# A change to a kernel

A Trainium2 kernel in raw Bass. Each change is traced through the code before it is run; then its result is given, and at the end why.

## The inputs

From the reference program:

~~~python
D_MODEL = 1024
BATCH = 1
SEQ = 512
DEPTH = 1
CHUNK = 64
HEAD_DIM = 64
N_HEADS_FOX = 8
N_HEADS_CHUNK = 8
WIDTH_FOX = N_HEADS_FOX * HEAD_DIM
WIDTH_CHUNK = N_HEADS_CHUNK * HEAD_DIM
LEFT_CHUNKS = 8
BAND_CHUNKS = LEFT_CHUNKS + 1
REL_CLIP = 128
Q_BLOCK = 128
D_FF = 2816
CONV_WIDTH = 3
LN_EPS = 1e-5
N_MOD = 6
PROJ_SIZES = (WIDTH_FOX, WIDTH_FOX, WIDTH_FOX, N_HEADS_FOX,
              WIDTH_CHUNK, WIDTH_CHUNK, WIDTH_CHUNK, D_MODEL, D_MODEL)
PROJ_COLS = sum(PROJ_SIZES)
DEPTH_2 = 2
N_MIXERS = 2
N_META = 16
N_HEADS = 16
QK_NOPE_DIM = 64
QK_ROPE_DIM = 32
QK_HEAD_DIM = QK_NOPE_DIM + QK_ROPE_DIM
V_HEAD_DIM = 64
Q_LORA_RANK = 384
KV_LORA_RANK = 256
ROPE_THETA = 10000.0
POOL_WINDOWS = (2, 4, 8, 16)
N_POOL_GROUPS = len(POOL_WINDOWS)
POOL_GROUP_DIM = D_MODEL // N_POOL_GROUPS
NORM_EPS = 1e-6
N_MLA_LAYERS = len(range(0, DEPTH_2, N_MIXERS))
N_POOL_LAYERS = DEPTH_2 - N_MLA_LAYERS
_drawn_inputs = setup_inputs
def setup_inputs(seed=0):
    out = dict(first_inputs(seed))
    for name, value in second_inputs(seed + 1).items():
        if name != "x":
            out[name + "_2"] = value
    return out
def setup_inputs(seed=0):
    import zlib
    import numpy as np
    out = dict(_drawn_inputs(seed))
    spreads = {}
    factors = {'rel_bias': 2.98, 'conv_b': 5.038, 'b_ada': 2.886, 'ffn_conv_b_2': 5.217}
    for name, (base, spread) in spreads.items():
        noise = np.random.default_rng([zlib.crc32(name.encode()), seed]).standard_normal(out[name].shape)
        drawn = base * np.exp(spread * noise) if base else spread * noise
        out[name] = __import__('jax').numpy.asarray(drawn.astype(out[name].dtype))
    for name, factor in factors.items():
        out[name] = (out[name] * factor).astype(out[name].dtype)
    return out
~~~

## The kernel

This version passes the check below. Parts that the changes do not touch are left out, as marked.

~~~python
from contextlib import ExitStack
import concourse.bass as bass
from concourse import mybir
P = 128
D = 1024
KD = D // P
S1 = 512
META = 16
S2 = S1 + META
H1 = 8
H2 = 16
FF = 2816
KF = FF // P
QB = 128
RQ, RKV = 384, 256
NOPE, ROPE = 64, 32
# ... lines 17 to 29 left out
ds = bass.ds
STAGES = [
# ... lines 32 to 43 left out
BATCH = {
# ... lines 45 to 52 left out
NB = {name: b for name, b, _ in STAGES}
FULL0, FREE0, _f, _u = {}, {}, 0, [0, 0, 0, 0]
def tiles_in(name, k, before=None):
# ... lines 56 to 61 left out
FREE_END = list(_u)
# ... lines 63 to 69 left out
ATT = {
# ... lines 71 to 90 left out
def program(nc, xT, meta, stream, ada, vecs, consts, rel, rope, yT):
    with ExitStack() as ctx:
        def sb(name, cols, dt=F32):
            return ctx.enter_context(nc.sbuf_tensor(name, [P, cols], dt))
        def region(*tensors):
            with ExitStack() as over:
                return [over.enter_context(nc.sbuf_tensor(n, [P, c], dt)) for n, c, dt in tensors]
        def sem(name):
            return ctx.enter_context(nc.semaphore(name))
# ... lines 100 to 104 left out
        work = sb("work", 4 * S2)
        RS = sb("RS", S2)
# ... lines 107 to 110 left out
        ones = sb("ones", P)
# ... lines 112 to 117 left out
        (m_out,) = region(("m_out", KD * S2, F32))
# ... lines 119 to 145 left out
        PS = ctx.enter_context(nc.psum_tensor("PS", [P, 4, 2 * 512], F32))
        w_in = [sem(f"w_in{i}") for i in range(RING)]
        w_hi_ok, w_lo_ok, w_used = sem("w_hi_ok"), sem("w_lo_ok"), sem("w_used")
        full = sem("full")
        free = [sem(f"free{i}") for i in range(4)]
        x_in, cst_in, set_up = sem("x_in"), sem("cst_in"), sem("set_up")
        ada_in = [sem(f"ada_in{i}") for i in range(4)]
        ada_used, ada_mm, cond_ok = sem("ada_used"), sem("ada_mm"), sem("cond_ok")
# ... lines 154 to 159 stand in the diff
        dve, act, pool = sem("dve_step"), sem("act_step"), sem("pool_step")
        f_z, f_e, f_ln, f_ok = sem("f_z"), sem("f_e"), sem("f_ln"), sem("f_ok")
        q_ok, v_ok = sem("q_ok"), sem("v_ok")
        tab_in, zero_ok, kr_ok, rope_hi = sem("tab_in"), sem("zero_ok"), sem("kr_ok"), sem("rope_hi")
        rope_lo = sem("rope_lo")
        stg_hi, stg_lo, rel_in, rel_ok = sem("stg_hi"), sem("stg_lo"), sem("rel_in"), sem("rel_ok")
        s_full, nmax_ok, p_ok, d_ok = sem("s_full"), sem("nmax_ok"), sem("p_ok"), sem("d_ok")
        pt_full, pt_hi, pt_lo, pv_done = sem("pt_full"), sem("pt_hi"), sem("pt_lo"), sem("pv_done")
        o_hi, o_lo = sem("o_hi"), sem("o_lo")
        g_ok, a_ok, m_ok, mh_ok, ml_ok = sem("g_ok"), sem("a_ok"), sem("m_ok"), sem("mh_ok"), sem("ml_ok")
        y_ok, c_ok, s_ok, mid_ok, midh_ok, midl_ok = (
            sem(s) for s in ("y_ok", "c_ok", "s_ok", "mid_ok", "midh_ok", "midl_ok"))
        out_done = sem("out_done")
        def x1(k):
            return X[:, k * S2 + META:(k + 1) * S2]
        def ht(t, k, n=S1):
            return t[:, k * S2:k * S2 + n]
        def v1(name, i):
            c = VEC[name]
            if isinstance(i, int):
                return vec[:, c + i:c + i + 1]
            return vec[:, ds(i + c, 1)]
# ... lines 182 to 188 left out
        def psum2(k):
            return PS[:, k, COL2:COL2 + S2]
        def psumT(k, T):
            return psum1(k) if T == S1 else psum2(k)
        def wait_tile(eng, name, bi, i, g=0):
            n, end, _ = BATCH[name][bi]
            if i == n - 1:
                eng.wait_ge(w_used, g * NB[name] + (BLK0[name] + end + 1 + RING))
            else:
                per = sum(x[0] - 1 for x in BATCH[name])
                own = sum(x[0] - 1 for x in BATCH[name][:bi])
                eng.wait_ge(full, g * per + (FULL0[name] + own + i + 1))
        def wait_out(eng, name, bi, i, g=0):
            eng.wait_ge(free[(BATCH[name][bi][2] + i) % 4], free_before(name, bi, i, g) + 2)
        def out_sem(name, bi, i):
            return free[(BATCH[name][bi][2] + i) % 4]
        class Chain:
            def __init__(self, eng, s):
                self.eng, self.s, self.base, self.k, self.g, self.per = eng, s, 0, 0, None, 0
            def done(self, ins):
                ins.then_inc(self.s, 1)
                self.k += 1
            def wait(self):
                n = self.base + self.k
                self.eng.wait_ge(self.s, n if self.g is None else self.g * self.per + n)
# ... lines 214 to 218 left out
        def over_pairs(eng, pairs, U, step, chain=None, per=0):
# ... lines 220 to 308 left out
        def _(pe):
            cnt_ = {"sq": 0, "norm": 0}
# ... lines 311 to 313 left out
            def spans(T):
                return [(0, S1, 0)] if T == S1 else [(0, HALF2, COL2), (HALF2, S2, COL2)]
            def mm3(out, w_h, w_l, x_h, x_l, cuts, start, stop):
                last = None
                for i, (w, x) in enumerate(((w_l, x_h), (w_h, x_l), (w_h, x_h))):
                    for a, b, c0 in cuts:
                        last = pe.matmul(out[:, c0 + a:c0 + b], w, x[:, a:b], start=start and i == 0,
# ... lines 321 to 324 left out
            def batch(name, bi, g, n, blocks, tiles, kks, cols, x, T, h_ready=None, w_tile=None):
                done = 0
                for bi_, b in enumerate(blocks):
# ... lines 328 to 330 left out
                    for m in range(tiles):
                        if bi_ == 0:
                            begin(name, bi, m, g)
                        for k in range(kk):
# ... lines 335 to 338 left out
                            last = mm3(PS[:, m, :], wtile(w_hi, slot, k, m, cols), wtile(w_lo, slot, k, m, cols),
# ... lines 340 to 345 left out
            def norm(n, T, ready, mean, src, four=0):
                if mean:
                    first = 3 if four else 0
                    for k in range(first, n):
                        if four and k == first:
                            pe.wait_ge(x4_ok, four)
                        elif ready is not None:
                            pe.wait_ge(ready[0], ready[1] + k + 1)
                        x = ht(m_out, 0) if four and k == first else src(k)
                        for a, b, c0 in spans(T):
                            last = pe.matmul(PS[:, 1, c0 + a:c0 + b], ones[:, :], x[:, a:b],
                                             start=k == first, stop=k == n - 1)
                    last.then_inc(n_mean, 1)
                if cnt_["norm"]:
                    pe.wait_ge(n_rs, cnt_["norm"])
                cnt_["norm"] += 1
                for k in range(n):
                    cnt_["sq"] += 1
                    pe.wait_ge(n_sq, cnt_["sq"])
                    for a, b, c0 in spans(T):
                        last = pe.matmul(PS[:, 0, c0 + a:c0 + b], ones[:, :], ht(work, k % (4 if mean else 2), T)[:, a:b],
                                         start=k == 0, stop=k == n - 1)
                    last.then_inc(n_sq_used, 1)
            def hx(T):
                return lambda k: (ht(H_hi, k, T), ht(H_lo, k, T))
            def attention(kind):
                tiles, keys, T, pairs, c0, u0, p0 = ATT[kind]
# ... lines 373 to 410 left out
                def turn_over(p, w):
# ... lines 412 to 416 left out
                    for j in range(i + 1):
                        k0, kn = keys[j]
                        o = 512 * (w % 2) + j * qn
                        last = pe.transpose(PS[0:kn, 2, o:o + qn], pb[0:qn, k0:k0 + kn], ident[0:qn, 0:qn])
                    last.then_inc(pt_full, 1)
                def outputs(p, par, late):
# ... lines 423 to 427 left out
                    for j in range(n):
# ... lines 429 to 437 left out
                        for n_, (l, r) in enumerate(((vl, sh), (vh, sl), (vh, sh))):
                            last = pe.matmul(
# ... lines 440 to 442 left out
                    last.then_inc(pv_done, 1)
# ... lines 444 to 471 left out
            def ada_turn(c):
                pe.wait_ge(ada_used, c * KD + (KD + 4))
                for m in range(KD):
                    last = pe.matmul(PS[:, 3, 512 + m:513 + m], ada_acc[:, m * P:(m + 1) * P], ones[:, 0:1],
                                     start=True, stop=True, skip_group_check=True)
                last.then_inc(ada_mm, 1)
# ... lines 478 to 483 left out
            with pe.Fori(0, 2) as g:
                for b in range(4):
                    slot = (BLK0["v"] + b) % RING
                    pe.wait_ge(w_lo_ok, g * 4 + (BLK0["v"] + b + 1 + RING))
                    for t in range(4):
                        if b == 0:
                            begin("v", 0, t, g)
                        for k in range(2):
# ... lines 492 to 494 left out
                            for j, (l, r) in enumerate(((H_lo, w_hi), (H_hi, w_lo), (H_hi, w_hi))):
                                last = pe.matmul(PS[:, t, 0:512], l[:, hs], r[:, wr],
                                                 start=kt == 0 and j == 0, stop=kt == 7 and j == 2)
                        if b == 3 and t < 3:
                            last.then_inc(full, 1)
                    last.then_inc(w_used, 1)
            for k in range(4):
                pe.wait_ge(free[k], FREE0["merge"][k] + 1)
# ... lines 503 to 521 left out
            def ffn(up, down, T, h0, mid0):
                with pe.Fori(0, 11) as g:
                    batch(up, 0, g, g * 4 + BLK0[up], range(4), 4, 2, 4, hx(T), T, h0)
                pe.wait_ge(midl_ok, mid0 + KF + 1)
                with pe.Fori(0, 2) as g:
                    batch(down, 0, g, g * 12 + BLK0[down], range(12), 4, DOWN_ROWS, 4,
                          lambda k: (ht(mid_hi, k, T), ht(mid_lo, k, T)), T)
            def norm_after(nxt, n, T, ready, mean, src, four=0):
# ... lines 530 to 535 stand in the diff
            norm_after("dqkv", KD, S1, (x_ok, 16), True, x1, 2)
            norm(KD, S2, None, False, None)
            batch("dqkv", 0, 0, BLK0["dqkv"], range(4), 4, 2, 4, hx(S2), S2, 16)
            batch("dqkv", 1, 0, BLK0["dqkv"], range(4, 6), 2, 4, 2, hx(S2), S2)
            norm_after("uq", 3, S2, None, False, None)
            norm(2, S2, None, False, None)
            pe.wait_ge(n_rs, cnt_["norm"])
            cx = lambda o: (lambda k: (ht(c_hi, o + k, S2), ht(c_lo, o + k, S2)))
            with pe.Fori(0, 2) as g:
                for b in range(4):
                    slot = (BLK0["uq"] + b) % RING
                    pe.wait_ge(w_lo_ok, g * 4 + (BLK0["uq"] + b + 1 + RING))
                    for j in range(2):
                        m = (2 * b + j) % 4
                        begin("uq", b, j, g)
                        for k in range(3):
                            pe.wait_ge(h_ok, 24 + k + 1)
                            xh, xl = cx(0)(k)
                            last = mm3(PS[:, m, :], wtile(w_hi, slot, k, j, 2), wtile(w_lo, slot, k, j, 2),
                                       xh, xl, spans(S2), k == 0, k == 2)
                        last.then_inc(full if j == 0 else w_used, 1)
            pe.wait_ge(h_ok, 29)
            for b in range(2):
                slot = (BLK0["uk"] + b) % RING
                pe.wait_ge(w_lo_ok, BLK0["uk"] + b + 1 + RING)
                for m in range(4):
                    begin("uk", b, m, 0)
                    for k in range(2):
                        xh, xl = cx(3)(k)
                        last = mm3(PS[:, m, :], wtile(w_hi, slot, k, m), wtile(w_lo, slot, k, m),
                                   xh, xl, spans(S2), k == 0, k == 1)
                    if m < 3:
                        last.then_inc(full, 1)
                last.then_inc(w_used, 1)
            for b in range(2):
                slot = (BLK0["uv"] + b) % RING
                pe.wait_ge(w_lo_ok, BLK0["uv"] + b + 1 + RING)
                for t in range(5):
                    begin("uv", b, t, 0)
                    t0 = KEYS2[t][0]
                    for k in range(2):
                        wr = slice(slot * BLK + k * 512, slot * BLK + k * 512 + 512)
                        cs = slice((3 + k) * S2 + t0, (3 + k) * S2 + t0 + P)
                        for j, (l, r) in enumerate(((c_lo, w_hi), (c_hi, w_lo), (c_hi, w_hi))):
                            last = pe.matmul(PS[:, t % 4, 0:512], l[:, cs], r[:, wr],
                                             start=k == 0 and j == 0, stop=k == 1 and j == 2)
                    if t < 4:
                        last.then_inc(full, 1)
                last.then_inc(w_used, 1)
            for k in range(4):
                pe.wait_ge(free[k], FREE0["wo"][k] + 1)
            attention("mla")["run"]()
            pe.wait_ge(o_lo, 16 + 1)
# ... lines 589 to 598 stand in the diff
                pe.wait_ge(w_lo_ok, BLK0["pool"] + b + 1 + RING)
                for m in range(4):
                    begin("pool", b, m, 0)
                    grp = m // 2
                    for k in range(2):
                        kt = (2 * b + grp) * 2 + k
                        pe.wait_ge(h_ok, 37 + kt + 1)
                        xh, xl = hx(S2)(kt)
                        last = mm3(PS[:, m, :], wtile(w_hi, slot, grp * 2 + k, m % 2, 2),
                                   wtile(w_lo, slot, grp * 2 + k, m % 2, 2), xh, xl, spans(S2), k == 0, k == 1)
# ... lines 609 to 620 stand in the diff
            def lower(n, slot):
                gp.wait_ge(w_hi_ok, n + 1)
                o = slice(slot * BLK, (slot + 1) * BLK)
                gp.tensor_tensor(w_lo[:, o], w_raw[:, o], w_hi[:, o].bitcast(F32), ALU.subtract)\
                  .then_inc(w_lo_ok, 1)
# ... lines 626 to 651 left out
            lower_blocks(BLK0["merge"] + RING, BLK0["wo"] + RING)
            gp.wait_ge(w_lo_ok, BLK0["wo"] + 2 * RING)
            for par, r in ((0, slice(64, 96)), (1, slice(32, 64))):
                gp.wait_ge(rope_hi, par + 1)
                gp.tensor_tensor(k2_lo[r, par * S2:(par + 1) * S2], kr[r, :],
                                 k2_hi[r, par * S2:(par + 1) * S2].bitcast(F32), ALU.subtract)\
                  .then_inc(rope_lo, 1)
            gp.wait_ge(rope_lo, 2)
            split_heads("mla")
# ... lines 661 to 667 stand in the diff
                act_.preload_act_table_set("natural_log_exp_and_others")
            def copy(out, in_, scale=1.0):
                return act_.activation(out, in_, ACT.Copy, scale=scale)
# ... lines 671 to 678 stand in the diff
                copy(w_hi[:, o], w_raw[:, o]).then_inc(w_hi_ok, 1)
            def stage(name, g=0, take=None):
                b = RING
                for bi, (_, end, _) in enumerate(BATCH[name]):
                    while b < end + RING:
                        upper(name, b, g)
                        b += 1
                    if take is not None:
                        take(bi)
                while b < NB[name] + RING:
                    upper(name, b, g)
                    b += 1
            def loop(name, turns, take=None, per=0):
                with act_.Fori(0, turns) as g:
                    chain.turn(g, per)
                    stage(name, g, None if take is None else lambda bi: take(g, bi))
                chain.end(turns)
            def norm(n, T, eps, src, ready, mean=False):
                if cnt_["t"]:
                    act_.wait_ge(h_ok, cnt_["t"])
                bufs = 4 if mean else 2
                for k in range(n):
                    if mean:
                        cnt_["xc"] += 1
                        act_.wait_ge(n_xc, cnt_["xc"])
                    else:
                        ready(k)
                    if k >= bufs:
# ... lines 707 to 712 stand in the diff
                                scale=1.0 / (n * P)).then_inc(n_ln, 1)
                act_.wait_ge(n_ln, cnt_["ln"])
                act_.activation(ht(work, 3, T), ht(work, 2, T), ACT.Exp, scale=-0.5).then_inc(n_r0, 1)
            def affine(gain, bias, n0):
# ... lines 717 to 722 stand in the diff
                    act_.wait_ge(t_ok, cnt_["t"])
                    copy(hi(k), ht(work, k % 2, T)).then_inc(t_hi, 1)
            def attention(kind):
                tiles, keys, T, pairs, c0, u0, p0 = ATT[kind]
# ... lines 727 to 730 left out
                def load_rel(p, par):
                    act_.dma_start(rel_raw[:, par * 256:(par + 1) * 256],
                                   rel[ds(p * 2 + par, 1)].rearrange("h p c -> p (h c)")).then_inc(rel_in, 16)
                def stage_head(p, par, j):
# ... lines 735 to 737 left out
                    if name == "v" and not (isinstance(p, int) and p0 + p + par == 0):
                        act_.wait_ge(pv_done, p * 4 + (4 * p0 + 2 * par))
                    copy(head_part(kind, name, par, 1), head_raw(kind, name, p, par)).then_inc(stg_hi, 1)
# ... lines 741 to 747 left out
                def weights(p, w):
# ... lines 749 to 758 left out
                    copy(dst[:, :].rearrange("p (j t) -> p j t", t=T)[:, 0:nj, q0:q0 + qn],
                         PS[:, 2, po:po + nj * qn].rearrange("p (j t) -> p j t", t=qn)).then_inc(pt_hi, 1)
                def take_out(p):
                    act_.wait_ge(pv_done, p * 4 + (4 * p0 + 6))
                    if mla:
                        copy(OK_hi[:, ds(p * S2 + SHIFT, S2)], PS[:, 3, 256:256 + S2]).then_inc(o_hi, 1)
                    else:
                        o = 8 if kind == "chunk" else 0
                        copy(O_split[:, ds(p * S1 + (o * S1 + SHIFT), S1)], PS[:, 3, 256:256 + S1]).then_inc(o_hi, 1)
                def stage(p, par, i):
                    if i < ns:
                        if kind == "chunk" and i == 0:
                            load_rel(p, par)
                        stage_head(p, par, i)
                def run(before=None, after=None):
                    def step(p, t, first, last):
# ... lines 775 to 782 left out
                        if par == 0:
                            stage(p, 1, i)
                        elif not last:
                            stage(p + 1, 0, i)
                        elif after is not None:
                            after["stage"](0, 0, i)
                        if t == 2 and not first:
                            take_out(p - 1)
                        elif t == 2 and before is not None:
                            before["last_out"]()
                    if before is None:
                        act_.wait_ge(pv_done, 4 * p0 + 2)
                        for i in range(ns):
                            stage(0, 0, i)
                    over_pairs(act_, pairs, U, step)
                    if after is None:
                        last_weights()
                        last_out()
                def last_weights():
                    weights(pairs - 1, U - 1)
# ... lines 803 to 809 stand in the diff
                        wait_tile(act_, up, 0, m, g)
                        c = layer * 8 * KF + 4 * m
                        act_.activation(ht(work, m, T), psumT(m, T), ACT.Identity,
                                        bias=v1("conv", g * 16 + (c + 3)), scale=v1("conv", g * 16 + (c + 2)))\
                            .then_inc(y_ok, 1)
                    for j in range(2):
                        wait_out(act_, up, 0, 2 * j, g)
                        act_.activation(ht(work, 2 * j, T), ht(work, 2 * j, T), ACT.Silu).then_inc(s_ok, 1)
                    for j in range(2):
                        act_.wait_ge(mid_ok, g * 2 + (mid0 + j + 1))
# ... lines 820 to 826 stand in the diff
            for b in range(RING):
                upper("forget", b)
            norm(KD, S1, 0, lambda k: ht(XC, k), None, True)
            split(KD, S1, lambda k: ht(H_hi, k))
            def take_forget(_):
                act_.wait_ge(f_z, 1)
                chain.done(act_.activation(work[0:8, 3 * S2:3 * S2 + S1], work[0:8, 3 * S2:3 * S2 + S1],
                                           ACT.Exp, scale=-1.0))
                chain.wait()
                act_.activation(work[0:8, 3 * S2:3 * S2 + S1], work[0:8, 3 * S2:3 * S2 + S1],
                                ACT.Ln, bias=1.0).then_inc(f_ln, 1)
            stage("forget", 0, take_forget)
            loop("qk", 4)
            loop("v", 2)
            act_.wait_ge(zero_ok, 4)
            for k in range(4):
                act_.wait_ge(free[k], FREE0["merge"][k] + 1)
# ... lines 844 to 846 left out
            def take_merge(g, bi):
                for m in range(4):
                    if bi in (0, 2):
# ... lines 850 to 854 left out
                        act_.activation(gate[:, m * S1:(m + 1) * S1], psum1(m), ACT.Sigmoid)\
                            .then_inc(out_sem("merge", bi, m), 1)
                    if bi == 3:
                        act_.wait_ge(a_ok, g * 4 + (4 + m + 1))
                        copy(mg_hi[:, ds((g * 4 + m) * S1, S1)], acc[:, m * S1:(m + 1) * S1]).then_inc(mh_ok, 1)
            loop("merge", 2, take_merge)
            log_and_exp()
            loop("out", 2)
            norm(KD, S1, 0, x1, None, True)
# ... lines 864 to 870 stand in the diff
            act_.dma_start(cos_t[:, :], rope[0]).then_inc(tab_in, 16)
            act_.dma_start(sin_t[:, :], rope[1]).then_inc(tab_in, 16)
            act_.wait_ge(x_in, 32)
            x2 = lambda k: ht(X, k, S2)
# ... lines 875 to 877 left out
            stage("dqkv")
# ... lines 879 to 883 left out
            def take_uq(g, bi):
                for j in range(2):
                    m = BATCH["uq"][bi][2] + j
                    wait_tile(act_, "uq", bi, j, g)
                    act_.activation(Q2[:, ds((g * 8 + (2 * bi + j)) * S2, S2)], psum2(m), ACT.Copy,
                                    scale=(NOPE + ROPE) ** -0.5).then_inc(q_ok, 1)
            loop("uq", 2, take_uq)
            def take_uk(bi):
                for m in range(4):
                    wait_tile(act_, "uk", bi, m)
                    copy(ht(K2, 4 * bi + m, S2), psum2(m)).then_inc(out_sem("uk", bi, m), 1)
            stage("uk", 0, take_uk)
            stage("uv")
            for k in range(4):
                act_.wait_ge(free[k], FREE0["wo"][k] + 1)
            act_.wait_ge(zero_ok, 8)
            act_.wait_ge(kr_ok, 2)
            for par, r in ((0, slice(64, 96)), (1, slice(32, 64))):
# ... lines 902 to 935 stand in the diff
            chain = Chain(v, dve)
            for k in range(4):
                v.sem_inc(free[k], 1)
            v.sem_inc(ada_used, 4)
# ... lines 940 to 944 left out
            def loop(turns, per, body):
                with v.Fori(0, turns) as g:
                    chain.turn(g, per)
                    body(g)
                chain.end(turns)
            def less_mean(n, T, src, xc):
                cnt_["mean"] += 1
                v.wait_ge(n_mean, cnt_["mean"])
                for k in range(n):
                    v.scalar_tensor_tensor(xc(k), psumT(1, T), -1.0 / (n * P), src(k), ALU.mult, ALU.add)\
                        .then_inc(n_xc, 1)
            def norm(n, T, eps, src=None, xc=None):
                if xc is not None:
                    less_mean(n, T, src, xc)
                cnt_["r0"] += 1
                a, b, r0 = ht(work, 0, T), ht(work, 1, T), ht(work, 3, T)
                rs = RS[:, 0:T]
                v.wait_ge(n_ln, cnt_["r0"])
                chain.done(v.tensor_scalar(b, psumT(0, T), 1.0 / (n * P), eps, ALU.mult, ALU.add))
                v.wait_ge(n_r0, cnt_["r0"])
                chain.done(v.scalar_tensor_tensor(a, r0, -0.5, r0, ALU.mult, ALU.mult))
                chain.wait()
                chain.done(v.tensor_tensor(a, a, b, ALU.mult))
                chain.wait()
                v.scalar_tensor_tensor(rs, a, 1.5, r0, ALU.add, ALU.mult).then_inc(n_rs, 1)
                v.wait_ge(n_rs, cnt_["r0"])
            def split(n, T, make, hi, lo):
                for k in range(n + 1):
                    if k < n:
                        if k >= 2:
                            v.wait_ge(h_ok, cnt_["hi"])
                        make(k, ht(work, k % 2, T)).then_inc(t_ok, 1)
                    if k:
                        cnt_["hi"] += 1
                        v.wait_ge(t_hi, cnt_["hi"])
                        v.tensor_tensor(lo(k - 1), ht(work, (k - 1) % 2, T), hi(k - 1).bitcast(F32), ALU.subtract)\
                            .then_inc(h_ok, 1)
            v.memset(ones[:, :], 1.0).then_inc(set_up, 1)
            v.memset(F_bf[:, :], 0.0).then_inc(set_up, 1)
            v.wait_ge(cst_in, 48)
            for t, src in ((ident_bf, ident[:, :]), (causal_bf, work[:, 0:P]), (chunk_bf, work[:, P:2 * P]),
                           (ident_r, ident[:, :])):
                v.tensor_copy(t[:, :], src).then_inc(set_up, 1)
# ... lines 988 to 991 left out
            def ada_part(c, g=None, k0=0, k1=KD):
                for k in range(k0, k1):
# ... lines 994 to 999 left out
                    else:
                        v.wait_ge(ada_used, off(n + 4, 8))
                        ins = v.scalar_tensor_tensor(ada_acc[:, :], w, cond[:, k:k + 1], ada_acc[:, :],
                                                     ALU.mult, ALU.add)
                    ins.then_inc(ada_used, 1)
            def ada_out(c, part):
# ... lines 1006 to 1013 left out
                chain.wait()
# ... lines 1015 to 1024 left out
            def modulated(src, scale, shift):
                def make(k, out):
                    chain.done(v.tensor_tensor(out, src(k), RS[:, 0:S1], ALU.mult))
                    chain.wait()
# ... lines 1029 to 1031 left out
            chain.wait()
# ... lines 1033 to 1036 left out
            v.tensor_scalar(fa, PS[0:8, 0, 0:S1], vec[0:8, VEC["b_f"]:VEC["b_f"] + 1], None, ALU.add)\
                .then_inc(free[0], 1)
# ... lines 1039 to 1078 left out
            def attention(kind):
                tiles, keys, T, pairs, c0, u0, p0 = ATT[kind]
# ... lines 1081 to 1168 left out
            def take_merge(g):
                v.wait_ge(ml_ok, g * 4 + 4)
                for bi in (1, 3):
                    for m in range(4):
# ... lines 1173 to 1175 left out
                        v.tensor_tensor(am if bi == 1 else gm, psum1(m), gm, ALU.mult)\
                            .then_inc(out_sem("merge", bi, m), 1)
                        if bi == 3:
                            wait_out(v, "merge", 3, m, g)
                            v.tensor_tensor(am, am, gm, ALU.add).then_inc(a_ok, 1)
                for m in range(4):
                    v.wait_ge(mh_ok, g * 4 + (m + 1))
                    o = (g * 4 + m) * S1
                    v.tensor_tensor(mg_lo[:, ds(o, S1)], acc[:, m * S1:(m + 1) * S1],
                                    mg_hi[:, ds(o, S1)].bitcast(F32), ALU.subtract).then_inc(ml_ok, 1)
            loop(2, 0, take_merge)
            def residual(name, part, x0):
                def body(g):
                    for m in range(4):
                        wait_tile(v, name, 0, m, g)
                        w = ht(work, m, S1)
                        v.tensor_scalar(w, psum1(m), modp[:, g * 4 + (part * 8 + m):g * 4 + (part * 8 + m) + 1], None, ALU.mult)\
                            .then_inc(free[m], 1)
                        wait_out(v, name, 0, m, g)
                        x = x1(g * 4 + m)
                        v.scalar_tensor_tensor(x, x, ALPHA, w, ALU.mult, ALU.add).then_inc(x_ok, 1)
# ... lines 1197 to 1201 left out
                chain.wait()
                v.tensor_tensor(s0, s0, s1, ALU.add).then_inc(x4_ok, 1)
                body(1)
            def scaled_x():
                for k in range(KD):
                    v.tensor_tensor(x1(k), x1(k), RS[:, 0:S1], ALU.mult).then_inc(xr_ok, 1)
            def ffn(up, T, layer, y0, mid0):
                def body(g):
                    for j in range(2):
                        for tap in range(2):
                            for m in (2 * j, 2 * j + 1):
                                if tap == 0:
                                    v.wait_ge(y_ok, g * 4 + (y0 + m + 1))
                                elif m == 2 * j:
                                    chain.wait()
                                y, u = ht(work, m, T), psumT(m, T)
                                s = 1 + tap
                                w = v1("conv", g * 16 + (layer * 8 * KF + 4 * m + 1 - tap))
                                ins = v.scalar_tensor_tensor(y[:, s:], u[:, :T - s], w, y[:, s:], ALU.mult, ALU.add)
                                chain.done(ins) if tap == 0 else ins.then_inc(free[m], 1)
                    for j in range(2):
                        v.wait_ge(s_ok, g * 2 + (mid0 + j + 1))
                        wait_out(v, up, 0, 2 * j + 1, g)
                        y = ht(work, 2 * j + 1, T)
                        v.tensor_tensor(y, ht(work, 2 * j, T), y, ALU.mult).then_inc(mid_ok, 1)
                    for j in range(2):
                        v.wait_ge(midh_ok, g * 2 + (mid0 + j + 1))
                        o = (g * 2 + j) * S2
                        v.tensor_tensor(mid_lo[:, ds(o, T)], ht(work, 2 * j + 1, T),
                                        mid_hi[:, ds(o, T)].bitcast(F32), ALU.subtract).then_inc(midl_ok, 1)
                loop(11, 4, body)
# ... lines 1233 to 1237 left out
            ffn("up_a", S1, 0, 0, 0)
            residual("down_a", 5, 16)
            norm(KD, S1, LN_EPS, x1, x1)
            scaled_x()
            x2 = lambda k: ht(X, k, S2)
            h2, l2 = (lambda k: ht(H_hi, k, S2)), (lambda k: ht(H_lo, k, S2))
# ... lines 1244 to 1249 stand in the diff
                    if k >= 2:
                        v.wait_ge(x_ok, x0 + k - 1)
                    chain.done(v.scalar_tensor_tensor(w, ht(m_out, k, S2), v1(gain, i0 + k), RS[:, :],
                                                      ALU.mult, ALU.mult))
                    chain.wait()
                    v.tensor_tensor(x2(k), x2(k), w, ALU.add).then_inc(x_ok, 1)
# ... lines 1256 to 1259 left out
            for bi, m, dst in [(0, i, ht(Q2, i, S2)) for i in range(4)] + [(1, 0, ht(Q2, 4, S2)), (1, 1, kr[:, :])]:
                wait_tile(v, "dqkv", bi, m)
                v.tensor_copy(dst, psum2(m)).then_inc(out_sem("dqkv", bi, m), 1)
# ... lines 1263 to 1265 left out
            for r in (slice(32, 64), slice(64, 96)):
                w = ht(K2, 0, S2)[r, :]
                chain.done(v.stream_shuffle(w, kr[r, :], swap))
                chain.wait()
                chain.done(v.tensor_tensor(w, w, sin_t[r, :], ALU.mult))
                chain.done(v.tensor_tensor(kr[r, :], kr[r, :], cos_t[r, :], ALU.mult))
                chain.wait()
                v.tensor_tensor(kr[r, :], kr[r, :], w, ALU.add).then_inc(kr_ok, 1)
# ... lines 1274 to 1281 left out
            def take_uq(g):
                s = (NOPE + ROPE) ** -0.5
                for bi in range(4):
                    for j in range(2):
# ... lines 1286 to 1288 left out
                        w = ht(work, j, S2)[r, :]
                        chain.wait()
                        v.wait_ge(q_ok, g * 8 + (2 * bi + j + 1))
                        chain.done(v.scalar_tensor_tensor(q, PS[r, m, COL2:COL2 + S2], s, cos_t[r, :], ALU.mult,
                                                          ALU.mult))
                        v.stream_shuffle(w, PS[r, m, COL2:COL2 + S2], swap).then_inc(out_sem("uq", bi, j), 1)
                        wait_out(v, "uq", bi, j, g)
                        chain.done(v.scalar_tensor_tensor(w, w, s, sin_t[r, :], ALU.mult, ALU.mult))
                        chain.wait()
                        chain.done(v.tensor_tensor(q, q, w, ALU.add))
            v.wait_ge(h_ok, cnt_["hi"])
            loop(2, 24, take_uq)
            chain.wait()
            for bi in range(2):
                for t in range(5):
                    wait_tile(v, "uv", bi, t)
                    o = t * D + bi * 512
                    v.tensor_copy(v_raw2[:, o:o + 512], PS[:, t % 4, 0:512]).then_inc(out_sem("uv", bi, t), 1)
# ... lines 1307 to 1317 stand in the diff
            def pooled(k, out):
                w = POOLS[k // 2]
                a = ht(pool_a, k % 2, S2)
                chain.done(v.scalar_tensor_tensor(a, x2(k), v1("mix_pre", KD + k), RS[:, :], ALU.mult, ALU.mult))
                s, step = a, 1
                bufs = [ht(pool_s, 0, S2), ht(pool_s, 1, S2)]
                while step < w:
                    chain.wait()
                    n = bufs.pop(0)
                    chain.done(v.tensor_copy(n[:, 0:step], s[:, 0:step]))
                    chain.done(v.tensor_tensor(n[:, step:], s[:, step:], s[:, :S2 - step], ALU.add))
                    if s is not a:
# ... lines 1330 to 1332 left out
                chain.wait()
                i = VEC["cnt"] + 16 * (k // 2)
                small_ = pool_c[:, 0:16]
                chain.done(v.tensor_tensor(small_, s[:, 0:16], vec[:, i:i + 16], ALU.mult))
                chain.done(v.scalar_tensor_tensor(out[:, 16:], s[:, 16:], 1.0 / w, a[:, 16:], ALU.mult,
                                                  ALU.subtract))
# ... lines 1339 to 1349 stand in the diff
    return a.reshape(-1, P, a.shape[-1])
def columns(a):
    return a.reshape(-1, P).T
def weight_stream(np, w):
# ... lines 1354 to 1359 left out
    def cut(m, c0, width, kk=2):
        m = rows(m[:, c0:c0 + width])
# ... lines 1362 to 1374 left out
    def ffn(up, down):
        a, b = (up[:, i * FF:(i + 1) * FF].reshape(D, KF, P) for i in range(2))
        both = np.stack([a, b], 2).reshape(D, 2 * FF)
        for g in range(11):
            cut(both, 512 * g, 512)
        for g in range(2):
            m, k = rows(down[:, 512 * g:512 * (g + 1)]), 0
            for n in DOWN_ROWS:
                put(m[k:k + n])
                k += n
# ... lines 1385 to 1419 left out
    for name, src in (("mix_pre", "norm_mix_pre_2"), ("mix_post", "norm_mix_post_2"),
                      ("ffn_pre", "norm_ffn_pre_2"), ("ffn_post", "norm_ffn_post_2"),
                      ("q_norm", "mla_q_norm_2"), ("kv_norm", "mla_kv_norm_2"), ("pool_scale", "pool_scale_2")):
# ... lines 1423 to 1465 left out
~~~

## The check

Each version is built for the chip and then run in the instruction-level simulator with its race detector on. The run must end, and the outputs must be finite and agree with the reference within bounds. A version can fail by a data race, a semaphore race, a deadlock, NaN or inf, wrong values, a read of memory that it has not written, or a refusal by the build. The simulator fills memory that was never written with NaN and refuses most reads of bytes that still belong to an earlier tile.

## Change 1, to the kernel above

~~~diff
--- before.py
+++ after.py
@@ -154,6 +154,7 @@
         n_mean, n_xc, n_sq, n_sq_used, n_ln, n_r0, n_rs = (
             sem(s) for s in ("n_mean", "n_xc", "n_sq", "n_sq_used", "n_ln", "n_r0", "n_rs"))
         t_ok, t_hi, h_ok = sem("t_ok"), sem("t_hi"), sem("h_ok")
+        sq4_ok, sum4_ok = sem("sq4_ok"), sem("sum4_ok")
         x4_ok = sem("x4_ok")
         xr_ok = sem("xr_ok")
         x_ok = sem("x_ok")
@@ -530,6 +531,21 @@
                 for k in (0, 1):
                     pe.wait_ge(free[k], FREE0[nxt][k] + 1)
                 norm(n, T, ready, mean, src, four)
+            def norm_four(nxt, n4):
+                pe.wait_ge(free[0], (FREE0[nxt] if nxt else FREE_END)[0] + 1)
+                pe.wait_ge(n_rs, cnt_["norm"])
+                cnt_["norm"] += 1
+                for m in range(-1, 4):
+                    if m < 0:
+                        pe.wait_ge(sum4_ok, n4)
+                    else:
+                        cnt_["sq"] += 1
+                        pe.wait_ge(n_sq, cnt_["sq"])
+                    src = RS[:, :] if m < 0 else ht(work, m, S2)
+                    for a, b, c0 in spans(S2):
+                        last = pe.matmul(PS[:, 0, c0 + a:c0 + b], ones[:, :], src[:, a:b], start=m < 0, stop=m == 3)
+                    if m >= 0:
+                        last.then_inc(n_sq_used, 1)
             norm_after("up_a", KD, S1, (x_ok, 0), True, x1, 1)
             norm_after("up_a", KD, S1, (x_ok, 8), True, x1)
             ffn("up_a", "down_a", S1, 8, 0)
@@ -589,10 +605,10 @@
             with pe.Fori(0, 2) as g:
                 batch("wo", 0, g, g * 4 + BLK0["wo"], range(4), 4, 2, 4,
                       lambda k: (OK_hi[:, SHIFT + k * S2:SHIFT + (k + 1) * S2], ht(OQ_lo, 2 * k, S2)), S2)
-            norm_after("up_b", KD, S2, None, False, None)
+            norm_four("up_b", 1)
             norm(KD, S2, None, False, None)
             ffn("up_b", "down_b", S2, 29, KF)
-            norm_after("pool", KD, S2, None, False, None)
+            norm_four("pool", 2)
             norm(KD, S2, None, False, None)
             for b in range(2):
                 slot = (BLK0["pool"] + b) % RING
@@ -609,12 +625,10 @@
                     if m < 3:
                         last.then_inc(full, 1)
                 last.then_inc(w_used, 1)
-            norm_after("up_c", KD, S2, None, False, None)
+            norm_four("up_c", 3)
             norm(KD, S2, None, False, None)
             ffn("up_c", "down_c", S2, 45, 2 * KF)
-            for k in (0, 1):
-                pe.wait_ge(free[k], FREE_END[k] + 1)
-            norm(KD, S2, None, False, None)
+            norm_four(None, 4)
         @block.gpsimd
         def _(gp):
             gp.sem_inc(w_lo_ok, RING)
@@ -661,7 +675,7 @@
             lower_blocks(BLK0["wo"] + RING, NBLK)
         @block.scalar
         def _(act_):
-            cnt_ = {"sq": 0, "xc": 0, "ln": 0, "t": 0}
+            cnt_ = {"sq": 0, "xc": 0, "ln": 0, "t": 0, "four": 0}
             chain = Chain(act_, act)
             act_.sem_inc(p_ok, 2)
             def log_and_exp():
@@ -671,8 +685,7 @@
             def upper(name, b, g=0):
                 n = BLK0[name] + b
                 slot = n % RING
-                per = NB[name] if not isinstance(g, int) else 0
-                g = g if per else 0
+                per = NB[name]
                 act_.wait_ge(w_in[slot], g * (16 * per // RING) + 16 * (n // RING + 1))
                 act_.wait_ge(w_used, g * per + (n + 1))
                 o = slice(slot * BLK, (slot + 1) * BLK)
@@ -707,6 +720,8 @@
                         act_.wait_ge(n_sq_used, cnt_["sq"] + 1 - bufs)
                     act_.activation(ht(work, k % bufs, T), src(k), ACT.Square).then_inc(n_sq, 1)
                     cnt_["sq"] += 1
+                deviation(n, T, eps)
+            def deviation(n, T, eps):
                 act_.wait_ge(n_sq_used, cnt_["sq"])
                 cnt_["ln"] += 1
                 act_.activation(ht(work, 2, T), psumT(0, T), ACT.Ln, bias=v1("eps", eps),
@@ -717,6 +732,22 @@
                 for k in range(KD):
                     act_.wait_ge(xr_ok, n0 + k + 1)
                     act_.activation(x1(k), x1(k), ACT.Identity, bias=v1(bias, k), scale=v1(gain, k)).then_inc(x_ok, 1)
+            def take_squared(name, scale=None):
+                cnt_["four"] += 1
+                def take(g, bi):
+                    half = bi if name == "pool" else g
+                    for m in range(4):
+                        wait_tile(act_, name, bi, m | 1 if name == "pool" else m, g)
+                        tile = ht(m_out, 4 * half + m, S2)
+                        copy(tile, psum2(m), 1.0 if scale is None else v1(scale, 4 * half + m))\
+                            .then_inc(out_sem(name, bi, m), 1)
+                        wait_out(act_, name, bi, m, g)
+                        if half and m == 0:
+                            act_.wait_ge(sum4_ok, cnt_["four"])
+                        act_.activation(ht(work, m, S2), tile, ACT.Square).then_inc(n_sq if half else sq4_ok, 1)
+                cnt_["sq"] += 4
+                for g in range(1 if name == "pool" else 2):
+                    stage(name, g, lambda bi: take(g, bi))
             def split(n, T, hi):
                 for k in range(n):
                     cnt_["t"] += 1
@@ -803,7 +834,7 @@
                 def last_out():
                     take_out(pairs - 1)
                 return {"run": run, "stage": stage, "last_weights": last_weights, "last_out": last_out}
-            def ffn(up, down, T, layer, mid0, y0, down_take=None, down_per=0):
+            def ffn(up, down, T, layer, mid0):
                 def take(g, _):
                     act_.wait_ge(midl_ok, g * 2 + (mid0 + 1))
                     for m in range(4):
@@ -820,7 +851,10 @@
                         copy(mid_hi[:, ds((g * 2 + j) * S2, T)], ht(work, 2 * j + 1, T)).then_inc(midh_ok, 1)
                 loop(up, 11, take)
                 log_and_exp()
-                loop(down, 2, down_take, down_per)
+                if T == S1:
+                    loop(down, 2)
+                else:
+                    take_squared(down)
             act_.wait_ge(cst_in, 48)
             act_.activation(cond[:, :], v1w("c", 8), ACT.Silu).then_inc(cond_ok, 1)
             log_and_exp()
@@ -864,7 +898,7 @@
             affine("ln1_g", "ln1_b", 0)
             norm(KD, S1, 0, lambda k: ht(XC, k), None, True)
             split(KD, S1, lambda k: ht(H_hi, k))
-            ffn("up_a", "down_a", S1, 0, 0, 0)
+            ffn("up_a", "down_a", S1, 0, 0)
             norm(KD, S1, 0, x1, None, True)
             affine("ln2_g", "ln2_b", KD)
             act_.wait_ge(w_used, BLK0["dqkv"] + RING)
@@ -902,34 +936,20 @@
                 copy(k2_hi[r, par * S2:(par + 1) * S2], kr[r, :]).then_inc(rope_hi, 1)
             act_.wait_ge(zero_ok, 10)
             attention("mla")["run"]()
-            def take_m(name):
-                def take(g, bi):
-                    for m in range(4):
-                        wait_tile(act_, name, bi, m, g)
-                        copy(m_out[:, ds((g * 4 + m) * S2, S2)], psum2(m)).then_inc(out_sem(name, bi, m), 1)
-                return take
-            def m_ready(name):
-                return lambda k: wait_out(act_, name, 0, k % 4, k // 4)
-            mt = lambda k: ht(m_out, k, S2)
-            loop("wo", 2, take_m("wo"))
-            norm(KD, S2, 1, mt, m_ready("wo"))
+            take_squared("wo")
+            deviation(KD, S2, 1)
             norm(KD, S2, 1, x2, x_new(32))
             split(KD, S2, lambda k: ht(H_hi, k, S2))
-            ffn("up_b", "down_b", S2, 1, KF, 44, take_m("down_b"))
-            norm(KD, S2, 1, mt, m_ready("down_b"))
+            ffn("up_b", "down_b", S2, 1, KF)
+            deviation(KD, S2, 1)
             norm(KD, S2, 1, x2, x_new(40))
             split(KD, S2, lambda k: ht(H_hi, k, S2))
-            def take_pool(bi):
-                for m in range(4):
-                    wait_tile(act_, "pool", bi, m | 1)
-                    act_.activation(ht(m_out, 4 * bi + m, S2), psum2(m), ACT.Copy,
-                                    scale=v1("pool_scale", 4 * bi + m)).then_inc(out_sem("pool", bi, m), 1)
-            stage("pool", 0, take_pool)
-            norm(KD, S2, 1, mt, lambda k: wait_out(act_, "pool", k // 4, k % 4))
+            take_squared("pool", "pool_scale")
+            deviation(KD, S2, 1)
             norm(KD, S2, 1, x2, x_new(48))
             split(KD, S2, lambda k: ht(H_hi, k, S2))
-            ffn("up_c", "down_c", S2, 2, 2 * KF, 88, take_m("down_c"))
-            norm(KD, S2, 1, mt, m_ready("down_c"))
+            ffn("up_c", "down_c", S2, 2, 2 * KF)
+            deviation(KD, S2, 1)
         @block.vector
         def _(v):
             cnt_ = {"r0": 0, "mean": 0, "hi": 0}
@@ -1244,6 +1264,13 @@
             def scaled(src, gain, i0):
                 return lambda k, out: v.scalar_tensor_tensor(out, src(k), v1(gain, i0 + k), RS[:, :],
                                                              ALU.mult, ALU.mult)
+            def add_four(n4):
+                v.wait_ge(sq4_ok, 4 * n4)
+                chain.done(v.tensor_tensor(RS[:, :], ht(work, 0, S2), ht(work, 1, S2), ALU.add))
+                w = ht(work, 2, S2)
+                chain.done(v.tensor_tensor(w, w, ht(work, 3, S2), ALU.add))
+                chain.wait()
+                v.tensor_tensor(RS[:, :], RS[:, :], w, ALU.add).then_inc(sum4_ok, 1)
             def post(gain, i0, x0):
                 for k in range(KD):
                     w = ht(work, 2 + k % 2, S2)
@@ -1307,11 +1334,13 @@
             for t in (k2_hi, k2_lo, v2_hi, v2_lo):
                 v.memset(t[:, :].bitcast(F32), 0.0).then_inc(zero_ok, 1)
             attention("mla")["run"]()
+            add_four(1)
             norm(KD, S2, RMS_EPS)
             post("mix_post", 0, 32)
             norm(KD, S2, RMS_EPS)
             split(KD, S2, scaled(x2, "ffn_pre", 0), h2, l2)
             ffn("up_b", S2, 1, 44, KF)
+            add_four(2)
             norm(KD, S2, RMS_EPS)
             post("ffn_post", 0, 40)
             norm(KD, S2, RMS_EPS)
@@ -1339,11 +1368,13 @@
                 chain.wait()
                 return v.tensor_tensor(out[:, 0:16], small_, a[:, 0:16], ALU.subtract)
             split(KD, S2, pooled, h2, l2)
+            add_four(3)
             norm(KD, S2, RMS_EPS)
             post("mix_post", KD, 48)
             norm(KD, S2, RMS_EPS)
             split(KD, S2, scaled(x2, "ffn_pre", KD), h2, l2)
             ffn("up_c", S2, 2, 88, 2 * KF)
+            add_four(4)
             norm(KD, S2, RMS_EPS)
             post("ffn_post", KD, 56)
 def rows(a):
~~~

### Trace

1. Hunks, in order.
- Semaphores: adds `sq4_ok` and `sum4_ok`.
- PE: adds `norm_four`. It uses PSUM slot 0, reads `RS` and `work[0..3]`, and waits on `free[0]`, `n_rs`, `sum4_ok`, `n_sq`.
- PE: four `norm_after`/`norm` calls become `norm_four(..., 1..4)`.
- ACT: `upper` always uses `per = NB[name]`; `deviation` is split out of `norm`.
- ACT: adds `take_squared`, which writes `m_out` and `work[m]` and increments `free`, `sq4_ok` or `n_sq`.
- ACT: `ffn` loses `down_take`. The calls `loop("wo")`, `stage("pool")` and `norm(KD, S2, 1, mt, ...)` go.
- DVE: adds `add_four` (reads `work[0..3]`, writes `work[2]` and `RS`), called four times.

2. `upper` with integer g. Callers that pass no g have g = 0, so `g * per` is 0. `take_squared` calls `stage(name, g, ...)` for g = 0, 1 in Python (only g = 0 for `pool`), and g = 1 adds `NB[name]` to the `w_used` threshold and `16 * per // RING` to `w_in`, the formula the register form used. The removed code already passed an integer, `k // 4`, to `wait_out`, so integer turns are legal there. No count shifts.

3. Square counts. Per call ACT makes four `sq4_ok` increments (half 0) and four `n_sq` increments (half 1), and adds 4 to `cnt_["sq"]`. PE takes four `n_sq` waits and gives four `n_sq_used`; the m = -1 matmul gives none. `deviation` waits for `n_sq_used` at the total. Both sides drop from 8 to 4, so the following `norm` on `x2` starts level. `add_four(n4)` waits for 4, 8, 12, 16 on `sq4_ok`, and `sum4_ok` is 1 to 4, matching `cnt_["four"]`. The counts agree.

4. Can the three engines block each other? ACT half 0 needs only PE tiles. DVE `add_four` needs the four half-0 squares. ACT half 1, m = 0 waits for `sum4_ok`, and the PE tiles of half 1 do not need it. PE `norm_four` comes after all tiles. No cycle appears.

5. `RS` as a matmul operand. `add_four` writes it in two steps with `chain.wait()` between, and the second increments `sum4_ok`. PE waits for that before m = -1. DVE rewrites `RS` only after `n_ln`, which follows `n_sq_used` of the last matmul; the Trainium skill's TensorE page says matmuls complete in program order, so the m = -1 read is finished by then. The next `RS` write is safe.

6. PSUM slot 0. `norm_four` waits on `free[0]` at `FREE0[nxt][0] + 1`, as `norm_after` did, so the copy out of slot 0 is done. Dropping `free[1]` matters only for slot 1, which held a mean; these calls passed `mean` False. The group starts at m = -1 and stops at m = 3.

7. What waits left with the removed ACT `norm(KD, S2, 1, mt, ...)`? Its first line is `if cnt_["t"]: act_.wait_ge(h_ok, cnt_["t"])`. That holds ACT's first write of `work` until DVE has finished every `lo` subtract of the preceding `split`, which reads `work[k % 2]`. `take_squared` writes `work[m]` and has no such wait. Each call needs another order.

8. For `wo`: the threshold was 29. PE runs `pe.wait_ge(h_ok, 29)` before `uk`, and `wo` tiles come later and after `o_lo` 17. ACT's `wait_tile` on a `wo` tile carries this. Closed for the split.

9. For `down_b` and `down_c`: PE passes `midl_ok` at `mid0 + KF + 1` before the down tiles, which covers the last `mid_lo` read of `work[1]` and `work[3]`. That comes after the earlier `split` on DVE's own wait chain. Half-0 squares wait on a down tile, so they follow. Closed.

10. For `pool`: the PE waits inside the tile, `pe.wait_ge(h_ok, 37 + kt + 1)` with `kt = (2 * b + grp) * 2 + k`. At b = 0, m = 0 and 1, `kt` is 0 and 1, so tile 1 needs only `h_ok` 39: `lo(0)` and `lo(1)`. All eight subtracts would be 45.

11. ACT at that point. `split(KD, ...)` ends with k = 7: it waits for `t_ok` of `make(7)` and issues `copy(hi(7), work[1])`. On DVE, `make(7)` was preceded by `v.wait_ge(h_ok, cnt_["hi"])`, which is 37 + 6 = 43, so ACT knows `lo(0..5)`. `lo(6)` reads `work[0]` and is issued after `make(7)`; `lo(7)` reads `work[1]` and is issued after t_hi for k = 7.

12. ACT then enters `stage("pool")`. Batch 0 is block 0 (`end` = 0), so the `while b < end + RING` loop issues no `upper` before `take(0)`. Half is 0, m = 0: `wait_tile(..., 0, 0 | 1)` asks for `full` of tile 1; the copy goes to `m_out`; `wait_out` waits on ACT's own `free` increment; `half and m == 0` is false, so `sum4_ok` is not waited on. Then Square writes `work[0]`. At m = 1, Square writes `work[1]` after the same `full` value.

13. Does anything carry `lo(6)` or `lo(7)` to ACT before those writes? `full` of tile 1 carries `h_ok` 39. `w_lo_ok` comes from gpsimd. `free` here comes from ACT. `begin` is left out, but it belongs to tiles 0 and 1, which precede the PE wait for `kt` 2. At m = 2, tile 3 carries only `h_ok` 41. Batch 1 would carry 45, but that is after the four writes. `add_four(3)` orders DVE after ACT, the other direction. Nothing orders DVE's reads of `work[0]` and `work[1]` before ACT's overwrites.

14. In the old order the first Square after `pool` had both the `h_ok` 45 wait and batch 1's tiles before it. In time, DVE's subtracts would probably finish first, since ACT does a copy of 528 columns before each square. That is likelihood, not order: engines run independently and meet only through semaphores.

15. Weighing. Counts, `RS`, PSUM and progress all close. The one open place is `take_squared("pool", ...)`: ACT's half-0 squares into `work[0]` and `work[1]` against DVE's `lo(6)` and `lo(7)` reads, because the `h_ok` wait went with the removed `norm`. The values may well be right in a run, so the forecast is that the race detector reports a write after read on `work`.

Verdict before the run: it fails with a data race (chance of passing: 10 in 100).

### Result

The version failed with a data race.

~~~text
RaceCondition: Single-core race (core 0)
WRITE(work) without proper synchronization with prior op READ(work) which is DVE instruction #1475, but this WRITE is only synchronized with DVE instructions through #1474.
Prior Instruction I-10463 : DVE TensorTensor wait:S[t_hi]>=44 out=[dt.float32r@H_lo_set+3168:[[4224, 128], [1, 528]]] in=[dt.float32@work_set:[[2112, 128], [1, 528]], dt.float32@H_hi_set+3168:[[4224, 128], [1, 528]]] op=AluOpType.subtract  update:S[h_ok]++1
Current Instruction I-7919 : ACT Activation wait:S[free0]>=59 out=[dt.float32@work_set:[[2112, 128], [1, 528]]] in=[dt.float32@m_out_set:[[4224, 128], [1, 528]], 0, 1, 0] func=ActivationFunctionType.Square  update:S[sq4_ok]++1
~~~

## Trying a fix

Steps 11 to 13 found it: I-10463, `t_hi` 44, is `lo(6)` reading `work[0]`; I-7919 is the pool Square overwriting it after `free0` 59. DVE #1474 is known to ACT, #1475 is not. `take_squared` needs the removed norm's `h_ok` wait, which also covers `lo(7)`.

~~~diff
--- before.py
+++ after.py
@@ -734,4 +734,5 @@
                     act_.activation(x1(k), x1(k), ACT.Identity, bias=v1(bias, k), scale=v1(gain, k)).then_inc(x_ok, 1)
             def take_squared(name, scale=None):
+                act_.wait_ge(h_ok, cnt_["t"])
                 cnt_["four"] += 1
                 def take(g, bi):
~~~

For `pool` the wait asks for `h_ok` 45, so both last subtracts precede every square. Those subtracts need only `t_hi`, already issued by ACT's `split`, so no cycle forms. The same line covers `wo`, `down_b` and `down_c`, where the count is already due. No increment is added. What remains is a second race hidden by the first, perhaps in `work`, `RS` or left-out aliases; the trace closes the printed ones. Chance of passing: 88 in 100.

The patched version passed the check.

The run confirms that no race remains in the simulator; the patched version was not run on a chip. The patch cures the fault but adds some order. Standing at the top of `take_squared`, the wait also holds the `pool` copies into `m_out` until `h_ok` 45, though only the squares touch `work`. It thus gives up the overlap of the first two copies with the last subtracts. No other printed place needs mending.

## Why change 1 failed

The rule comes from the code: an overwrite of `work` needs a wait that implies another engine's earlier read has finished.

Before the change the pool take wrote only `m_out`. The squares came later in `norm`, behind its opening wait on `h_ok`, and that wait protected the last reads of `work` by the split.

The Trainium skill's overview calls unsynchronised access by independent engines a real hazard, so a chip could compute a wrong `H_lo`. No chip run shows whether it would.

The trace in hindsight. The trace's forecast of a data race was right. Steps 10 to 13 decided it, and their counts hold: 37 + 6 = 43 and 37 + 8 = 45. The result names `lo(6)` on `work[0]`. `lo(7)` on `work[1]` follows from the same counts but was not named. Step 12's `end` = 0 and tile count rest on the left-out `BATCH`, and step 13 on the left-out `begin`; the message agrees with both. The patched version runs the same counts, `RS` handoff and PSUM waits, so the closures of steps 2 to 6 stand in the simulator. For the `split` reads it does not test steps 8 and 9, since the new `h_ok` wait is in the shared `take_squared` and so also guards `wo`, `down_b` and `down_c`.

To carry over. When a pass over a shared scratch buffer moves ahead of its old place, list the waits that opened the old routine and, for each call, find the wait that still covers the last reader. Of other engines' work, a wait on a matmul tile covers only what PE had waited for up to that tile, not what its later tiles wait for.
